# A change to a kernel

A Trainium2 kernel in Tile. Each change is traced through the code before it is run; then its result is given, and at the end why.

## The inputs

From the reference program:

~~~python
D_MODEL = 1024
BATCH = 1
SEQ = 512
DEPTH = 1
CHUNK = 64
DN_HEADS = 8
DN_HEAD_DIM = 128
DN_WIDTH = DN_HEADS * DN_HEAD_DIM
DN_CONV = 4
CM_WIDTH = D_MODEL
CM_KERNEL = 31
N_BRANCH = 2
FFN_HIDDEN = -(-8 * D_MODEL // (3 * 256)) * 256
EPS = 1e-6
SPLITS = (DN_WIDTH, 2 * DN_WIDTH, 3 * DN_WIDTH, 4 * DN_WIDTH,
          4 * DN_WIDTH + DN_HEADS, 4 * DN_WIDTH + 2 * DN_HEADS,
          4 * DN_WIDTH + 2 * DN_HEADS + 2 * CM_WIDTH)
IN_COLS = 4 * DN_WIDTH + 2 * DN_HEADS + 2 * CM_WIDTH + N_BRANCH * D_MODEL
kernel_name = "hybrid_gdn_conformer_gated_block"
_drawn_inputs = setup_inputs
def setup_inputs(seed: int = 0) -> dict:
    key = jax.random.key(seed)
    ks = jax.random.split(key, 24)
    L = DEPTH
    nrm = lambda k, shape, fan_in: jax.random.normal(k, shape, jnp.float32) * (fan_in ** -0.5)
    gain = lambda k, shape: 1.0 + 0.02 * jax.random.normal(k, shape, jnp.float32)
    small = lambda k, shape: 0.01 * jax.random.normal(k, shape, jnp.float32)
    dt = jnp.exp(jax.random.uniform(ks[7], (L, DN_HEADS), jnp.float32, np.log(1e-3), np.log(1e-1)))
    return {
        "x": jax.random.normal(ks[0], (BATCH, SEQ, D_MODEL), jnp.float32),
        "norm1_w": gain(ks[1], (L, D_MODEL)),
        "w_in": nrm(ks[2], (L, D_MODEL, IN_COLS), D_MODEL),
        "b_glu": small(ks[3], (L, 2 * CM_WIDTH)),
        "b_gates": small(ks[4], (L, N_BRANCH * D_MODEL)),
        "dn_conv_w": nrm(ks[5], (L, DN_CONV, 3 * DN_WIDTH), DN_CONV),
        "dn_A_log": jnp.log(jax.random.uniform(ks[6], (L, DN_HEADS), jnp.float32, 1.0, 16.0)),
        "dn_dt_bias": dt + jnp.log(-jnp.expm1(-dt)),
        "dn_norm_w": gain(ks[8], (L, DN_HEAD_DIM)),
        "dn_w_o": nrm(ks[9], (L, DN_WIDTH, D_MODEL), DN_WIDTH),
        "cm_dw_w": nrm(ks[10], (L, CM_KERNEL, CM_WIDTH), CM_KERNEL),
        "cm_dw_b": small(ks[11], (L, CM_WIDTH)),
        "cm_ln_w": gain(ks[12], (L, CM_WIDTH)),
        "cm_ln_b": small(ks[13], (L, CM_WIDTH)),
        "cm_w_pw2": nrm(ks[14], (L, CM_WIDTH, D_MODEL), CM_WIDTH),
        "cm_b_pw2": small(ks[15], (L, D_MODEL)),
        "w_out": nrm(ks[16], (L, D_MODEL, D_MODEL), D_MODEL),
        "norm2_w": gain(ks[17], (L, D_MODEL)),
        "ffn_w_gate_up": nrm(ks[18], (L, D_MODEL, 2 * FFN_HIDDEN), D_MODEL),
        "ffn_w_down": nrm(ks[19], (L, FFN_HIDDEN, D_MODEL), FFN_HIDDEN),
        "norm_f_w": gain(ks[20], (D_MODEL,)),
    }
def setup_inputs(seed=0):
    import zlib
    import numpy as np
    out = dict(_drawn_inputs(seed))
    spreads = {}
    factors = {'norm1_w': 3.893,
     'b_glu': 62.169,
     'b_gates': 23.287,
     'dn_norm_w': 33.151,
     'cm_dw_b': 44.884,
     'cm_ln_w': 57.648,
     'cm_ln_b': 200.0,
     'cm_b_pw2': 185.964,
     'norm2_w': 12.751,
     'norm_f_w': 25.656}
    for name, (base, spread) in spreads.items():
        noise = np.random.default_rng([zlib.crc32(name.encode()), seed]).standard_normal(out[name].shape)
        drawn = base * np.exp(spread * noise) if base else spread * noise
        out[name] = __import__('jax').numpy.asarray(drawn.astype(out[name].dtype))
    for name, factor in factors.items():
        out[name] = (out[name] * factor).astype(out[name].dtype)
    return out
~~~

## The kernel

This version passes the check below.

~~~python
from contextlib import ExitStack
import concourse.bass as bass
from concourse import mybir
from concourse._compat import with_exitstack
F32 = mybir.dt.float32
F32R = mybir.dt.float32r
I32 = mybir.dt.int32
AF = mybir.ActivationFunctionType
ALU = mybir.AluOpType
PSUM = bass.MemoryType.PSUM
DRAM = bass.MemoryType.DRAM
P = 128
T = 512
NT = 4
D = 1024
KD = 8
H = 8
FF = 22
OFF = 1600
EPS = 1e-6
@with_exitstack
def block_kernel(ctx, tc, a):
    nc = tc.nc
    V, S, G, PE = nc.vector, nc.scalar, nc.gpsimd, nc.tensor
    base = ctx.enter_context(tc.tile_pool(name="base", bufs=1))
    wp = ctx.enter_context(tc.tile_pool(name="wp", bufs=3))
    dram = ctx.enter_context(tc.tile_pool(name="scr", bufs=2, space=DRAM))
    def load(name, shape, eng=None):
        t = base.tile(shape, F32, name=name)
        (eng or nc.gpsimd).dma_start(t, a[name])
        return t
    cst = load("cst", [P, 7, P], nc.scalar)
    ident, tri, suf, mid, ones, neg, idc = (cst[:, i, :] for i in range(7))
    vec = load("vec", [P, 90], nc.scalar)
    b_glu, b_gate = vec[:, 16:32], vec[:, 32:48]
    dw_b, ln_w, ln_b, b_pw2 = vec[:, 48:56], vec[:, 56:64], vec[:, 64:72], vec[:, 72:80]
    dnw = vec[:, 80:81]
    rowp = load("rowp", [P, 2, H], nc.scalar)
    c4w = load("c4w", [P, 24, 4])
    c31w = load("c31w", [P, KD, 31])
    half = base.tile([P, 1], F32, name="half")
    V.memset(half, -0.5)
    epsc = base.tile([P, 1], F32, name="epsc")
    V.memset(epsc, EPS)
    hh = base.tile([P, KD, T], F32R, name="hh")
    hl = base.tile([P, KD, T], F32R, name="hl")
    def unit(ap):
        raw = wp.tile([P, 1024], F32, name="raw")
        nc.sync.dma_start(raw, ap)
        hi = wp.tile([P, 1024], F32R, name="whi")
        S.activation(hi, raw, AF.Copy)
        lo = wp.tile([P, 1024], F32R, name="wlo")
        V.tensor_tensor(out=lo, in0=raw, in1=hi.bitcast(F32), op=ALU.subtract)
        return hi, lo
    def split3(ps, wt, xh, xl, first, last, mv=False):
        wh, wl = wt
        terms = ((wh, xh), (wh, xl), (wl, xh))
        for i, (w, m) in enumerate(terms):
            l, r = (m, w) if mv else (w, m)
            PE.matmul(ps, l, r, start=first and i == 0, stop=last and i == 2)
    def col_tile(ps, ap, xh, xl):
        hi, lo = unit(ap)
        for k in range(KD):
            s = slice(k * P, (k + 1) * P)
            split3(ps, (hi[:, s], lo[:, s]), xh[:, k, :], xl[:, k, :], k == 0, k == KD - 1)
    def rms_transposed(xt, w, ps_pool, tag, tmp):
        ss = tmp.tile([P, NT], F32, name="rms_ss", bufs=1)
        for n in range(NT):
            sq = tmp.tile([P, D], F32, name="rms_sq", bufs=1)
            S.activation(sq, xt[:, n, :], AF.Square, accum_out=ss[:, n:n + 1])
            rs = tmp.tile([P, 2], F32, name="rms_rs")
            G.tensor_scalar(out=rs[:, 0:1], in0=ss[:, n:n + 1], scalar1=1.0 / D, scalar2=EPS,
                            op0=ALU.mult, op1=ALU.add)
            G.tensor_tensor(out=rs[:, 1:2], in0=rs[:, 0:1], in1=half, op=ALU.pow)
            xs = tmp.tile([P, D], F32, name="rms_xs")
            V.scalar_tensor_tensor(out=xs, in0=xt[:, n, :], scalar=rs[:, 1:2], in1=w, op0=ALU.mult, op1=ALU.mult)
            ts = slice(n * P, (n + 1) * P)
            for j in range(2):
                ps = ps_pool.tile([P, 4, P], F32, name=tag)
                for c in range(4):
                    k = 4 * j + c
                    PE.transpose(ps[:, c, :], xs[:, k * P:(k + 1) * P], ident)
                k4 = slice(4 * j, 4 * j + 4)
                S.activation(hh[:, k4, ts], ps, AF.Copy)
                V.tensor_tensor(out=hl[:, k4, ts], in0=ps, in1=hh[:, k4, ts].bitcast(F32), op=ALU.subtract)
    def rsqrt(x, y, t):
        V.tensor_scalar(out=y.bitcast(I32), in0=x.bitcast(I32), scalar1=-0.5, scalar2=1597463007.0,
                        op0=ALU.mult, op1=ALU.add)
        for _ in range(3):
            V.tensor_tensor(out=t, in0=y, in1=y, op=ALU.mult)
            V.scalar_tensor_tensor(out=t, in0=t, scalar=-0.5, in1=x, op0=ALU.mult, op1=ALU.mult)
            V.scalar_tensor_tensor(out=y, in0=t, scalar=1.5, in1=y, op0=ALU.add, op1=ALU.mult)
    pa_ = ctx.enter_context(tc.tile_pool(name="pA", bufs=1))
    oh = pa_.tile([P, KD, T], F32R, name="A")
    keep = ctx.enter_context(ExitStack())
    kp = keep.enter_context(tc.tile_pool(name="keep", bufs=1))
    ol = kp.tile([P, KD, T], F32R, name="ol")
    cv = [kp.tile([P, T], F32, name="cv", bufs=KD) for _ in range(KD)]
    tp = keep.enter_context(tc.tile_pool(name="tp", bufs=2))
    psm = keep.enter_context(tc.tile_pool(name="psm", bufs=3, space=PSUM))
    ph1 = ctx.enter_context(ExitStack())
    psg = ph1.enter_context(tc.tile_pool(name="psg", bufs=2, space=PSUM))
    psb = ph1.enter_context(tc.tile_pool(name="psb", bufs=1, space=PSUM))
    pst = ph1.enter_context(tc.tile_pool(name="pst", bufs=2, space=PSUM))
    dtd = dram.tile([H, P, NT, P], F32, name="dtd", bufs=1)
    with tc.tile_pool(name="st", bufs=2) as st:
        xt = st.tile([P, NT, D], F32, name="xt", bufs=1)
        for n in range(NT):
            nc.sync.dma_start(xt[:, n, :], a["x"][n])
        nw = st.tile([P, D], F32, name="nw", bufs=1)
        nc.scalar.dma_start(nw, a["n1w"].partition_broadcast(P))
        rms_transposed(xt, nw, psg, "g", st)
        wb = st.tile([P, KD, 16], F32, name="wb", bufs=1)
        nc.scalar.dma_start(wb, a["wba"])
        wbh = st.tile([P, KD, 16], F32R, name="wbh", bufs=1)
        V.tensor_copy(out=wbh, in_=wb)
        wbl = st.tile([P, KD, 16], F32R, name="wbl", bufs=1)
        V.tensor_tensor(out=wbl, in0=wb, in1=wbh.bitcast(F32), op=ALU.subtract)
        ps = psm.tile([P, T], F32, name="mm")
        for k in range(KD):
            split3(ps[0:16, :], (wbh[:, k, :], wbl[:, k, :]), hh[:, k, :], hl[:, k, :], k == 0, k == KD - 1)
        ba = st.tile([16, T], F32, name="ba", bufs=1)
        S.activation(ba, ps[0:16, :], AF.Copy)
        bap = psg.tile([P, 4, P], F32, name="g")
        for n in range(NT):
            PE.transpose(bap[:, n, 0:16], ba[:, n * P:(n + 1) * P], ident[0:16, 0:16])
        sm = base.tile([P, 6, NT, H], F32, name="sm")
        beta, nbeta, kdf, egc, negc, egl = (sm[:, i] for i in range(6))
        sw = st.tile([P, 6, NT, H], F32, name="sw", bufs=1)
        ax, t0, sp, u, g, mc = (sw[:, i] for i in range(6))
        S.activation(beta, bap[:, :, 0:8], AF.Sigmoid)
        V.tensor_scalar(out=nbeta, in0=beta, scalar1=-1.0, scalar2=None, op0=ALU.mult)
        V.tensor_tensor(out=ax, in0=bap[:, :, 8:16],
                        in1=rowp[:, 1:2, :].broadcast_to([P, NT, H]), op=ALU.add)
        nea = st.tile([P, H], F32, name="nea", bufs=1)
        S.activation(nea, rowp[:, 0, :], AF.Exp)
        V.tensor_scalar(out=nea, in0=nea, scalar1=-1.0, scalar2=None, op0=ALU.mult)
        V.tensor_scalar(out=t0, in0=ax, scalar1=-1.0, scalar2=None, op0=ALU.mult)
        V.tensor_tensor(out=t0, in0=t0, in1=ax, op=ALU.min)
        S.activation(t0, t0, AF.Exp)
        V.tensor_scalar(out=u, in0=t0, scalar1=1.0, scalar2=None, op0=ALU.add)
        S.activation(sp, u, AF.Ln)
        V.scalar_tensor_tensor(out=t0, in0=u, scalar=-1.0, in1=t0, op0=ALU.add, op1=ALU.subtract)
        V.reciprocal(out=u, in_=u)
        V.tensor_tensor(out=t0, in0=t0, in1=u, op=ALU.mult)
        V.tensor_tensor(out=sp, in0=sp, in1=t0, op=ALU.subtract)
        V.scalar_tensor_tensor(out=sp, in0=ax, scalar=0.0, in1=sp, op0=ALU.max, op1=ALU.add)
        V.tensor_tensor(out=g, in0=sp, in1=nea.rearrange("p (a h) -> p a h", a=1).broadcast_to([P, NT, H]),
                        op=ALU.mult)
        gps = psg.tile([P, 4, P], F32, name="g")
        fl = lambda t: t.rearrange("p n h -> p (n h)")
        for i, m in enumerate((tri, suf, ones, mid)):
            PE.matmul(gps[:, i, 0:32], m, fl(g), start=True, stop=True)
        S.activation(fl(egc), gps[:, 0, 0:32], AF.Exp)
        S.activation(fl(kdf), gps[:, 1, 0:32], AF.Exp)
        S.activation(fl(egl), gps[:, 2, 0:32], AF.Exp)
        V.tensor_scalar(out=negc, in0=egc, scalar1=-1.0, scalar2=None, op0=ALU.mult)
        V.tensor_copy(out=fl(mc), in_=gps[:, 3, 0:32])
        for h in range(H):
            ps = psg.tile([P, 4, P], F32, name="g")
            dd = st.tile([P, NT, P], F32, name="dd")
            for n in range(NT):
                PE.matmul(ps[:, n, :], g[:, n, h:h + 1].broadcast_to([P, P]), mid, start=True, stop=True)
            for n in range(NT):
                V.scalar_tensor_tensor(out=dd[:, n, :], in0=ps[:, n, :], scalar=mc[:, n, h:h + 1], in1=neg,
                                       op0=ALU.subtract, op1=ALU.add)
            S.activation(dd, dd, AF.Exp)
            nc.gpsimd.dma_start(dtd[h], dd)
    gp = ph1.enter_context(tc.tile_pool(name="gp", bufs=1))
    Y = gp.tile([P, NT, P], F32, name="Y")
    X = gp.tile([P, NT, P], F32, name="X")
    for t in (X, Y):
        G.memset(t, 0.0)
    def proj(j):
        ps = psm.tile([P, T], F32, name="mm")
        hi, lo = unit(a["win"][j])
        for k in range(KD):
            s = slice(k * P, (k + 1) * P)
            split3(ps, (hi[:, s], lo[:, s]), hh[:, k, :], hl[:, k, :], k == 0, k == KD - 1)
            yield
        return ps
    def conv4(j, name):
        ps = yield from proj(j)
        acc = tp.tile([P, T], F32, name="acc4")
        S.activation(acc, ps, AF.Copy, scale=c4w[:, j, 3:4])
        for k in (2, 1, 0):
            s = 3 - k
            V.scalar_tensor_tensor(out=acc[:, s:], in0=ps[:, :T - s], scalar=c4w[:, j, k:k + 1],
                                   in1=acc[:, s:], op0=ALU.mult, op1=ALU.add)
        o = gp.tile([P, NT, P], F32, name=name, bufs=1 if name == "vT" else 2)
        S.activation(o.rearrange("p n t -> p (n t)"), acc, AF.Silu)
        return o
    def bc(t):
        return t.rearrange("p (n a) -> p n a", a=1).broadcast_to([P, t.shape[1], P])
    def tok(src, pool, tag):
        ps = pool.tile([P, 4, P], F32, name=tag)
        for n in range(NT):
            PE.transpose(ps[:, n, :], src[:, n, :], ident)
        return ps
    def front(h, kT):
        DT = gp.tile([P, NT, P], F32, name="DT")
        nc.sync.dma_start(DT, dtd[h])
        sq = gp.tile([P, P], F32, name="sq")
        ss = gp.tile([P, 9, NT], F32, name="ss", bufs=2)
        ps = tok(kT, psg, "g")
        for n in range(NT):
            S.activation(sq, ps[:, n, :], AF.Square, accum_out=ss[:, 0, n:n + 1])
        kd = gp.tile([P, 3, P], F32, name="kd", bufs=2)
        for n in range(3):
            S.activation(kd[:, n, :], ps[:, n, :], AF.Copy, scale=kdf[:, n, h:h + 1])
        kk, rk, nk, nb2, b2 = ss[:, 3], ss[:, 4], ss[:, 5], ss[:, 6], ss[:, 7]
        V.tensor_scalar(out=kk, in0=ss[:, 0], scalar1=EPS, scalar2=None, op0=ALU.add)
        V.reciprocal(out=rk, in_=kk)
        V.tensor_tensor(out=nb2, in0=rk, in1=nbeta[:, :, h], op=ALU.mult)
        V.tensor_tensor(out=b2, in0=rk, in1=beta[:, :, h], op=ALU.mult)
        ps = psg.tile([P, 4, P], F32, name="g")
        for n in range(NT):
            PE.matmul(ps[:, n, :], kT[:, n, :], kT[:, n, :], start=True, stop=True)
        Un = gp.tile([P, NT, P], F32, name="Un", bufs=2)
        for n in range(NT):
            V.scalar_tensor_tensor(out=Un[:, n, :], in0=ps[:, n, :], scalar=nb2[:, n:n + 1], in1=DT[:, n, :],
                                   op0=ALU.mult, op1=ALU.mult)
        cp = gp.tile([P, NT, 32], F32, name="cp")
        for b in range(4):
            b32 = slice(32 * b, 32 * b + 32)
            S.copy(out=cp[b32], in_=Un[b32, :, b32])
        sc1 = dram.tile([4, 32, NT, 32], F32, name="sc1")
        sc2 = dram.tile([4, 32, NT, 16], F32, name="sc2")
        nc.sync.dma_start(sc1.rearrange("b k n c -> (b k) n c"), cp)
        nc.sync.dma_start(sc2.rearrange("b k n c -> (b k) n c"), cp[:, :, 16:32])
        U1 = gp.tile([P, 16, NT, 32], F32, name="U1")
        U2 = gp.tile([P, 16, NT, 16], F32, name="U2")
        for b in range(4):
            b32 = slice(32 * b, 32 * b + 32)
            nc.sync.dma_start(U1[b32].rearrange("p k n c -> p (k n c)"),
                              sc1[b, 0:16].rearrange("k n c -> (k n c)").partition_broadcast(32))
            nc.sync.dma_start(U2[b32].rearrange("p k n c -> p (k n c)"),
                              sc2[b, 16:32].rearrange("k n c -> (k n c)").partition_broadcast(32))
        y = gp.tile([P, NT, 32], F32, name="y", bufs=2)
        S.copy(out=y, in_=idc.rearrange("p (n c) -> p n c", n=NT))
        for k in range(31):
            w = 31 - k
            uk = U1[:, k, :, k + 1:] if k < 16 else U2[:, k - 16, :, k - 15:]
            tm = gp.tile([P, NT, 32], F32, name="ytm")
            G.tensor_tensor(out=tm[:, :, 0:w], in0=uk, in1=y[:, :, k:k + 1].broadcast_to([P, NT, w]), op=ALU.mult)
            G.tensor_tensor(out=y[:, :, k + 1:], in0=y[:, :, k + 1:], in1=tm[:, :, 0:w], op=ALU.add)
        return DT, ss, sq, kd, b2, Un, y
    def front2(kT, qT, vT, DT, ss, sq):
        kk, rk, nk = ss[:, 3], ss[:, 4], ss[:, 5]
        rsqrt(kk, rk, ss[:, 8])
        V.tensor_tensor(out=nk, in0=kk, in1=rk, op=ALU.mult)
        ps = tok(vT, psg, "g")
        Vp = gp.tile([P, NT, P], F32, name="Vp", bufs=2)
        V.tensor_tensor(out=Vp, in0=ps, in1=bc(nk), op=ALU.mult)
        ps = psg.tile([P, 4, P], F32, name="g")
        for n in range(NT):
            PE.matmul(ps[:, n, :], kT[:, n, :], qT[:, n, :], start=True, stop=True)
        at = gp.tile([P, NT, P], F32, name="at", bufs=2)
        V.tensor_tensor(out=at, in0=ps, in1=DT, op=ALU.mult)
        ps = tok(qT, psg, "g")
        for n in range(NT):
            S.activation(sq, ps[:, n, :], AF.Square, accum_out=ss[:, 1, n:n + 1])
        return Vp, at
    def back(h, kT, qT, ss, kd, b2, Un, Vp, at, y, zs):
        sq = gp.tile([P, P], F32, name="sqb")
        xc = gp.tile([P, NT, 32], F32, name="xc")
        V.transpose(out=xc.rearrange("p n c -> p (n c)"), in_=y.rearrange("p n c -> p (n c)"))
        if h:
            for t, r, c in ((Y, (0, 64), (64, 128)), (Y, (0, 32), (32, 64)), (Y, (64, 96), (96, 128)),
                            (X, (32, 64), (0, 32)), (X, (96, 128), (64, 96))):
                V.memset(t[r[0]:r[1], :, c[0]:c[1]], 0.0)
        for b in range(4):
            b32 = slice(32 * b, 32 * b + 32)
            V.tensor_copy(out=X[b32, :, b32], in_=xc[b32])
            S.copy(out=Y[b32, :, b32], in_=y[b32])
        def merge():
            ps = psb.tile([P, 4, P], F32, name="b")
            for n in range(NT):
                PE.matmul(ps[:, n, :], Un[:, n, :], X[:, n, :], start=True, stop=True)
            Q = gp.tile([P, NT, P], F32, name="Q")
            S.activation(Q, ps, AF.Copy)
            step(3)
            ps = psb.tile([P, 4, P], F32, name="b")
            for n in range(NT):
                PE.matmul(ps[:, n, :], Q[:, n, :], Y[:, n, :], start=True, stop=True)
            return ps
        ps = merge()
        step(1)
        for b in (0, 2):
            r, c = slice(32 * b, 32 * b + 32), slice(32 * b + 32, 32 * b + 64)
            V.tensor_copy(out=Y[r, :, c], in_=ps[r, :, c])
            for n in range(NT):
                V.transpose(out=X[c, n, r], in_=Y[r, n, c])
        step(4)
        ps = merge()
        V.tensor_copy(out=Y[0:64, :, 64:128], in_=ps[0:64, :, 64:128])
        step(2)
        o = gp.tile([P, NT, P], F32, name="o", bufs=2)
        Sp = None
        for n in range(NT):
            pp = pst.tile([P, P], F32, name="sp", bufs=1)
            ps = pst.tile([P, 4, P], F32, name="st", bufs=1)
            if n == 0:
                R = Vp[:, 0, :]
            else:
                PE.matmul(pp, kT[:, n, :], Sp, start=True, stop=True)
                R = gp.tile([P, P], F32, name="R", bufs=2)
                V.scalar_tensor_tensor(out=R, in0=pp, scalar=negc[:, n, h:h + 1], in1=Vp[:, n, :],
                                       op0=ALU.mult, op1=ALU.add)
                step(1)
                PE.matmul(ps[:, 2, :], qT[:, n, :], Sp, start=True, stop=True)
                step(2)
            PE.matmul(ps[:, 1, :], Y[:, n, :], R, start=True, stop=True)
            w = gp.tile([P, P], F32, name="w", bufs=2)
            S.activation(w, ps[:, 1, :], AF.Copy, scale=b2[:, n:n + 1])
            step(3)
            if n < NT - 1:
                PE.matmul(pp, kd[:, n, :], w, start=True, stop=True)
                Sn = gp.tile([P, P], F32, name="S", bufs=2)
                if n == 0:
                    V.tensor_copy(out=Sn, in_=pp)
                else:
                    V.scalar_tensor_tensor(out=Sn, in0=Sp, scalar=egl[:, n, h:h + 1], in1=pp,
                                           op0=ALU.mult, op1=ALU.add)
            PE.matmul(ps[:, 3, :], at[:, n, :], w, start=True, stop=True)
            if n == 0:
                S.activation(o[:, 0, :], ps[:, 3, :], AF.Copy)
            else:
                Ae = gp.tile([P, P], F32, name="Ae", bufs=2)
                S.activation(Ae, ps[:, 2, :], AF.Copy, scale=egc[:, n, h:h + 1])
                V.tensor_tensor(out=o[:, n, :], in0=ps[:, 3, :], in1=Ae, op=ALU.add)
            S.activation(sq, o[:, n, :], AF.Square, accum_out=ss[:, 2, n:n + 1])
            if n < NT - 1:
                Sp = Sn
                step(3)
        V.tensor_scalar(out=ss[:, 3], in0=ss[:, 1], scalar1=EPS, scalar2=EPS * 128.0, op0=ALU.add, op1=ALU.mult)
        V.scalar_tensor_tensor(out=ss[:, 3], in0=ss[:, 2], scalar=1.0 / 128.0, in1=ss[:, 3],
                               op0=ALU.mult, op1=ALU.add)
        rsqrt(ss[:, 3], ss[:, 4], ss[:, 8])
        for n in range(NT):
            S.activation(o[:, n, :], o[:, n, :], AF.Copy, scale=ss[:, 4, n:n + 1])
        return h, o, zs
    def finish(h, o, zs):
        ps = tok(o, psb, "b")
        V.scalar_tensor_tensor(out=zs, in0=ps.rearrange("p n t -> p (n t)"), scalar=dnw,
                               in1=zs, op0=ALU.mult, op1=ALU.mult)
        S.activation(oh[:, h, :], zs, AF.Copy)
        V.tensor_tensor(out=ol[:, h, :], in0=zs, in1=oh[:, h, :].bitcast(F32), op=ALU.subtract)
    def glu(i):
        pb = yield from proj(40 + i)
        sg = tp.tile([P, T], F32, name="sg")
        S.activation(sg, pb, AF.Sigmoid, bias=b_glu[:, 8 + i:9 + i])
        pa = yield from proj(32 + i)
        c = tp.tile([P, T + 30], F32, name="c", bufs=3)
        V.memset(c[:, 0:30], 0.0)
        V.scalar_tensor_tensor(out=c[:, 30:], in0=pa, scalar=b_glu[:, i:i + 1], in1=sg, op0=ALU.add, op1=ALU.mult)
        cs.append(c)
    sacc = tp.tile([P, T], F32, name="sacc", bufs=1)
    def conv31(i, c):
        acc = cv[i]
        S.activation(acc, c[:, 0:T], AF.Identity, scale=c31w[:, i, 0:1], bias=dw_b[:, i:i + 1])
        for k in range(1, 31):
            V.scalar_tensor_tensor(out=acc, in0=c[:, k:k + T], scalar=c31w[:, i, k:k + 1], in1=acc,
                                   op0=ALU.mult, op1=ALU.add)
        if i == 1:
            V.tensor_tensor(out=sacc, in0=cv[0], in1=cv[1], op=ALU.add)
        elif i > 1:
            V.tensor_tensor(out=sacc, in0=sacc, in1=cv[i], op=ALU.add)
    sgd = [dram.tile([P, T], F32, name="sgd", bufs=16) for _ in range(16)]
    def gate(i):
        ps = yield from proj(48 + i)
        sg = tp.tile([P, T], F32, name="sg")
        S.activation(sg, ps, AF.Sigmoid, bias=b_gate[:, i:i + 1])
        nc.sync.dma_start(sgd[i], sg)
    def ln_mean():
        ps = psm.tile([P, T], F32, name="mm")
        PE.matmul(ps, ones, sacc, start=True, stop=True)
        mu = tp.tile([P, T], F32, name="pa", bufs=1)
        S.activation(mu, ps, AF.Copy, scale=1.0 / D)
        vacc = tp.tile([P, T], F32, name="sacc", bufs=1)
        for i in range(KD):
            V.tensor_tensor(out=cv[i], in0=cv[i], in1=mu, op=ALU.subtract)
            if i == 0:
                S.activation(vacc, cv[i], AF.Square)
            else:
                sq2 = tp.tile([P, T], F32, name="acc4")
                S.activation(sq2, cv[i], AF.Square)
                G.tensor_tensor(out=vacc, in0=vacc, in1=sq2, op=ALU.add)
        return vacc
    def ln_norm(vacc):
        ps = psm.tile([P, T], F32, name="mm")
        PE.matmul(ps, ones, vacc, start=True, stop=True)
        rstd = tp.tile([P, T], F32, name="pa", bufs=1)
        S.activation(rstd, ps, AF.Sqrt, scale=1.0 / D, bias=epsc)
        V.reciprocal(out=rstd, in_=rstd)
        for i in range(KD):
            V.tensor_tensor(out=cv[i], in0=cv[i], in1=rstd, op=ALU.mult)
            S.activation(cv[i], cv[i], AF.Silu, scale=ln_w[:, i:i + 1], bias=ln_b[:, i:i + 1])
    cs = []
    queue = []
    def step(n):
        while n and queue:
            try:
                next(queue[0])
                n -= 1
            except StopIteration:
                queue.pop(0)
    def head(h, done):
        k_ = yield from conv4(8 + h, "kT")
        q_ = yield from conv4(h, "qT")
        v = conv4(16 + h, "vT")
        for _ in range(2):
            next(v)
            yield
        DT, ss, sq, kd, b2, Un, y = front(h, k_)
        v_ = yield from v
        pz = yield from proj(24 + h)
        z_ = tp.tile([P, T], F32, name="zs", bufs=3)
        S.activation(z_, pz, AF.Silu)
        if ended:
            finish(*ended.pop(0))
        Vp, at = front2(k_, q_, v_, DT, ss, sq)
        done.append((h, k_, q_, ss, kd, b2, Un, Vp, at, y, z_))
    done, ended = [], []
    ng = nglu = nconv = 0
    for h in range(H + 1):
        ready = len(cs)
        if h < H:
            queue.append(head(h, done))
            for _ in range(2 if h == 0 else 1):
                if nglu < KD:
                    queue.append(glu(nglu))
                    nglu += 1
            if h > 1:
                queue.append(gate(ng))
                ng += 1
        else:
            while ng < 13:
                queue.append(gate(ng))
                ng += 1
        step(8)
        if h:
            ended.append(back(*done[h - 1]))
        step(-1)
        prio = tc.cur_priority
        tc.cur_priority = prio + OFF
        while nconv < ready:
            conv31(nconv, cs[nconv])
            nconv += 1
        tc.cur_priority = prio
    for e in ended:
        finish(*e)
    vacc = ln_mean()
    for i in range(ng, 16):
        queue.append(gate(i))
    step(-1)
    ph1.close()
    ph2 = ctx.enter_context(ExitStack())
    mp = ph2.enter_context(tc.tile_pool(name="mp", bufs=2))
    psw = ph2.enter_context(tc.tile_pool(name="psw", bufs=5, space=PSUM))
    def gate_of(i):
        sg = mp.tile([P, T], F32, name="gsl", bufs=2)
        nc.sync.dma_start(sg, sgd[i])
        return sg
    mas = []
    for j in range(KD):
        if j == 3:
            ln_norm(vacc)
        ps = psm.tile([P, T], F32, name="mm")
        col_tile(ps, a["wo"][j], oh, ol)
        ma = mp.tile([P, T], F32, name="ma", bufs=KD + 1)
        V.tensor_tensor(out=ma, in0=ps, in1=gate_of(j), op=ALU.mult)
        mas.append(ma)
    yh = mp.tile([P, KD, T], F32R, name="yh", bufs=1)
    yl = mp.tile([P, KD, T], F32R, name="yl", bufs=1)
    for i in range(KD):
        S.activation(yh[:, i, :], cv[i], AF.Copy)
        V.tensor_tensor(out=yl[:, i, :], in0=cv[i], in1=yh[:, i, :].bitcast(F32), op=ALU.subtract)
    mh, ml = [], []
    y1 = pa_.tile([P, NT, D], F32, name="A")
    for n in range(NT):
        nc.sync.dma_start(y1[:, n, :], a["x"][n])
    for j in range(KD):
        ps = psm.tile([P, T], F32, name="mm")
        col_tile(ps, a["wpw"][j], yh, yl)
        mb = tp.tile([P, T], F32, name="acc4")
        V.scalar_tensor_tensor(out=mb, in0=ps, scalar=b_pw2[:, j:j + 1], in1=gate_of(8 + j), op0=ALU.add, op1=ALU.mult)
        V.tensor_tensor(out=mb, in0=mb, in1=mas[j], op=ALU.add)
        mh.append(mp.tile([P, T], F32R, name="ma", bufs=KD + 1))
        ml.append(kp.tile([P, T], F32R, name="cv", bufs=KD))
        S.activation(mh[j], mb, AF.Copy)
        V.tensor_tensor(out=ml[j], in0=mb, in1=mh[j].bitcast(F32), op=ALU.subtract)
    def tok_mm(pool, tag, wname, kts, xh, xl, add, dst):
        for hf in range(2):
            acc = [pool.tile([P, T], F32, name=tag) for _ in range(NT)]
            nu, tail = kts // 2, 3 if hf == 1 else 0
            def part(n, kp2, w):
                hi, lo = w
                ts = slice(n * P, (n + 1) * P)
                for kk in range(2):
                    k = 2 * kp2 + kk
                    s = slice(kk * 512, kk * 512 + 512)
                    split3(acc[n], (hi[:, s], lo[:, s]), xh[k][:, ts], xl[k][:, ts],
                           k == 0, k == kts - 1, mv=True)
            for kp2 in range(nu - tail):
                w = unit(a[wname][hf, kp2])
                for n in range(NT):
                    part(n, kp2, w)
            ws = [unit(a[wname][hf, kp2]) for kp2 in range(nu - tail, nu)]
            for n in range(NT):
                for i, w in enumerate(ws):
                    part(n, nu - tail + i, w)
            cs = slice(hf * 512, hf * 512 + 512)
            for n in range(NT):
                V.tensor_tensor(out=dst[:, n, cs], in0=acc[n], in1=add[:, n, cs], op=ALU.add)
    tok_mm(psw, "w", "wout", KD, mh, ml, y1, y1)
    ph2.close()
    keep.close()
    fp = ctx.enter_context(tc.tile_pool(name="fp", bufs=2))
    psf = ctx.enter_context(tc.tile_pool(name="psf", bufs=4, space=PSUM))
    psd = ctx.enter_context(tc.tile_pool(name="psd", bufs=4, space=PSUM))
    nfw = fp.tile([P, D], F32, name="nfw", bufs=1)
    nc.gpsimd.dma_start(nfw, a["nfw"].partition_broadcast(P))
    nw2 = fp.tile([P, D], F32, name="nw2", bufs=1)
    nc.gpsimd.dma_start(nw2, a["n2w"].partition_broadcast(P))
    rms_transposed(y1, nw2, psf, "f", fp)
    fh = [fp.tile([P, T], F32R, name="fh", bufs=FF) for _ in range(FF)]
    fl_ = [fp.tile([P, T], F32R, name="fl", bufs=FF) for _ in range(FF)]
    for f in range(FF):
        pg = psf.tile([P, T], F32, name="f")
        col_tile(pg, a["wgu"][f], hh, hl)
        sg = fp.tile([P, T], F32, name="fsg")
        S.activation(sg, pg, AF.Silu)
        pu = psf.tile([P, T], F32, name="f")
        col_tile(pu, a["wgu"][FF + f], hh, hl)
        fm = fp.tile([P, T], F32, name="fm")
        V.tensor_tensor(out=fm, in0=pu, in1=sg, op=ALU.mult)
        S.activation(fh[f], fm, AF.Copy)
        V.tensor_tensor(out=fl_[f], in0=fm, in1=fh[f].bitcast(F32), op=ALU.subtract)
    tok_mm(psd, "d", "wdn", FF, fh, fl_, y1, y1)
    ss = fp.tile([P, 3, NT], F32, name="fss", bufs=1)
    for n in range(NT):
        sq = fp.tile([P, D], F32, name="rms_sq", bufs=1)
        S.activation(sq, y1[:, n, :], AF.Square, accum_out=ss[:, 0, n:n + 1])
        G.tensor_scalar(out=ss[:, 1, n:n + 1], in0=ss[:, 0, n:n + 1], scalar1=1.0 / D, scalar2=EPS,
                        op0=ALU.mult, op1=ALU.add)
        G.tensor_tensor(out=ss[:, 2, n:n + 1], in0=ss[:, 1, n:n + 1], in1=half, op=ALU.pow)
        ot = fp.tile([P, D], F32, name="rms_xs")
        V.scalar_tensor_tensor(out=ot, in0=y1[:, n, :], scalar=ss[:, 2, n:n + 1], in1=nfw,
                               op0=ALU.mult, op1=ALU.mult)
        nc.sync.dma_start(a["out"][n], ot)
def _layout(i):
    import numpy as np
    f = {k: np.asarray(v) for k, v in i.items()}
    c = np.ascontiguousarray
    col = lambda w: c(w.reshape(w.shape[0] // P, P, w.shape[1] // P, P).transpose(2, 1, 0, 3)
                      .reshape(w.shape[1] // P, P, w.shape[0]))
    row = lambda w: c(w.reshape(w.shape[0] // 256, 2, P, 2, 512).transpose(3, 0, 2, 1, 4)
                      .reshape(2, w.shape[0] // 256, P, 1024))
    pv = lambda v: v.reshape(-1, P).T
    w_in = f["w_in"][0]
    o = {}
    o["x"] = c(f["x"][0].reshape(NT, P, D))
    o["win"] = col(np.concatenate([w_in[:, :4096], w_in[:, 4112:]], axis=1))
    o["wba"] = c(w_in[:, 4096:4112].reshape(KD, P, 16).transpose(1, 0, 2))
    o["wo"] = col(f["dn_w_o"][0])
    o["wpw"] = col(f["cm_w_pw2"][0])
    o["wout"] = row(f["w_out"][0])
    o["wgu"] = col(f["ffn_w_gate_up"][0])
    o["wdn"] = row(f["ffn_w_down"][0])
    o["c4w"] = c(f["dn_conv_w"][0].reshape(4, 24, P).transpose(2, 1, 0))
    o["c31w"] = c(f["cm_dw_w"][0].reshape(31, KD, P).transpose(2, 1, 0))
    pad = np.zeros((P, 9), np.float32)
    o["vec"] = c(np.concatenate(
        [pv(f[k][0]) for k in ("norm1_w", "norm2_w", "b_glu", "b_gates", "cm_dw_b", "cm_ln_w", "cm_ln_b",
                               "cm_b_pw2", "dn_norm_w")] + [pad], axis=1))
    o["rowp"] = c(np.broadcast_to(np.stack([f["dn_A_log"][0], f["dn_dt_bias"][0]]), (P, 2, H)))
    o["n1w"], o["n2w"], o["nfw"] = c(f["norm1_w"][0]), c(f["norm2_w"][0]), c(f["norm_f_w"])
    p, q = np.arange(P)[:, None], np.arange(P)[None, :]
    cst = [p == q, p <= q, p > q,
           ((q >= 64) & (p >= 64) & (p <= q)) * 1.0 - ((q < 64) & (p > q) & (p < 64)) * 1.0,
           np.ones((P, P)), (p > q) * -1e30, (p % 32) == (q % 32)]
    o["cst"] = c(np.stack([np.asarray(m, np.float32) for m in cst], axis=1))
    return o
def kernel(**inputs):
    import numpy as _np
    import concourse.bacc as _bacc
    import concourse.tile as _tile
    from concourse import mybir as _mybir
    from concourse.bass_utils import run_bass_kernel_spmd as _run
    nc = _bacc.Bacc("TRN2", target_bir_lowering=False, num_devices=1)
    arrays, aps = {}, {}
    for name, v in _layout(inputs).items():
        arrays[f"in_{name}_dram"] = v
        aps[name] = nc.dram_tensor(f"in_{name}_dram", v.shape, _mybir.dt.from_np(v.dtype), kind="ExternalInput").ap()
    aps["out"] = nc.dram_tensor("out_0_dram", (NT, P, D), _mybir.dt.float32, kind="ExternalOutput").ap()
    with _tile.TileContext(nc) as tc:
        block_kernel(tc, aps)
    r = _run(nc, [arrays], core_ids=[0])
    return r.results[0]["out_0_dram"].reshape(1, T, D)
~~~

## The check

Each version is built for the chip and then run in the instruction-level simulator with its race detector on. The run must end, and the outputs must be finite and agree with the reference within bounds. A version can fail by a data race, a semaphore race, a deadlock, NaN or inf, wrong values, a read of memory that it has not written, or a refusal by the build. The simulator fills memory that was never written with NaN and refuses most reads of bytes that still belong to an earlier tile. Tile gives a tile its slot at its first write; tiles of one tag take their slots in the order in which the code first writes them, while other ready work may be reordered; a deadlock over slots is found when the kernel is built.

## Change 1, to the kernel above

~~~diff
--- before.py
+++ after.py
@@ -40,6 +40,8 @@
     c31w = load("c31w", [P, KD, 31])
     half = base.tile([P, 1], F32, name="half")
     V.memset(half, -0.5)
+    half4 = base.tile([P, NT], F32, name="half4")
+    V.memset(half4, -0.5)
     epsc = base.tile([P, 1], F32, name="epsc")
     V.memset(epsc, EPS)
     hh = base.tile([P, KD, T], F32R, name="hh")
@@ -83,13 +85,6 @@
                 k4 = slice(4 * j, 4 * j + 4)
                 S.activation(hh[:, k4, ts], ps, AF.Copy)
                 V.tensor_tensor(out=hl[:, k4, ts], in0=ps, in1=hh[:, k4, ts].bitcast(F32), op=ALU.subtract)
-    def rsqrt(x, y, t):
-        V.tensor_scalar(out=y.bitcast(I32), in0=x.bitcast(I32), scalar1=-0.5, scalar2=1597463007.0,
-                        op0=ALU.mult, op1=ALU.add)
-        for _ in range(3):
-            V.tensor_tensor(out=t, in0=y, in1=y, op=ALU.mult)
-            V.scalar_tensor_tensor(out=t, in0=t, scalar=-0.5, in1=x, op0=ALU.mult, op1=ALU.mult)
-            V.scalar_tensor_tensor(out=y, in0=t, scalar=1.5, in1=y, op0=ALU.add, op1=ALU.mult)
     pa_ = ctx.enter_context(tc.tile_pool(name="pA", bufs=1))
     oh = pa_.tile([P, KD, T], F32R, name="A")
     keep = ctx.enter_context(ExitStack())
@@ -102,7 +97,7 @@
     psg = ph1.enter_context(tc.tile_pool(name="psg", bufs=2, space=PSUM))
     psb = ph1.enter_context(tc.tile_pool(name="psb", bufs=1, space=PSUM))
     pst = ph1.enter_context(tc.tile_pool(name="pst", bufs=2, space=PSUM))
-    dtd = dram.tile([H, P, NT, P], F32, name="dtd", bufs=1)
+    mrow = dram.tile([H, NT, P], F32, name="mrow", bufs=1)
     with tc.tile_pool(name="st", bufs=2) as st:
         xt = st.tile([P, NT, D], F32, name="xt", bufs=1)
         for n in range(NT):
@@ -124,10 +119,10 @@
         bap = psg.tile([P, 4, P], F32, name="g")
         for n in range(NT):
             PE.transpose(bap[:, n, 0:16], ba[:, n * P:(n + 1) * P], ident[0:16, 0:16])
-        sm = base.tile([P, 6, NT, H], F32, name="sm")
-        beta, nbeta, kdf, egc, negc, egl = (sm[:, i] for i in range(6))
-        sw = st.tile([P, 6, NT, H], F32, name="sw", bufs=1)
-        ax, t0, sp, u, g, mc = (sw[:, i] for i in range(6))
+        sm = base.tile([P, 7, NT, H], F32, name="sm")
+        beta, nbeta, kdf, egc, negc, egl, nmc = (sm[:, i] for i in range(7))
+        sw = st.tile([P, 5, NT, H], F32, name="sw", bufs=1)
+        ax, t0, sp, u, g = (sw[:, i] for i in range(5))
         S.activation(beta, bap[:, :, 0:8], AF.Sigmoid)
         V.tensor_scalar(out=nbeta, in0=beta, scalar1=-1.0, scalar2=None, op0=ALU.mult)
         V.tensor_tensor(out=ax, in0=bap[:, :, 8:16],
@@ -155,21 +150,18 @@
         S.activation(fl(kdf), gps[:, 1, 0:32], AF.Exp)
         S.activation(fl(egl), gps[:, 2, 0:32], AF.Exp)
         V.tensor_scalar(out=negc, in0=egc, scalar1=-1.0, scalar2=None, op0=ALU.mult)
-        V.tensor_copy(out=fl(mc), in_=gps[:, 3, 0:32])
-        for h in range(H):
-            ps = psg.tile([P, 4, P], F32, name="g")
-            dd = st.tile([P, NT, P], F32, name="dd")
-            for n in range(NT):
-                PE.matmul(ps[:, n, :], g[:, n, h:h + 1].broadcast_to([P, P]), mid, start=True, stop=True)
-            for n in range(NT):
-                V.scalar_tensor_tensor(out=dd[:, n, :], in0=ps[:, n, :], scalar=mc[:, n, h:h + 1], in1=neg,
-                                       op0=ALU.subtract, op1=ALU.add)
-            S.activation(dd, dd, AF.Exp)
-            nc.gpsimd.dma_start(dtd[h], dd)
+        V.tensor_scalar(out=fl(nmc), in0=gps[:, 3, 0:32], scalar1=-1.0, scalar2=None, op0=ALU.mult)
+        mps = psg.tile([P, 4, P], F32, name="g")
+        PE.matmul(mps[0:32, 0, :], fl(g), mid, start=True, stop=True)
+        mr = st.tile([32, P], F32, name="mr", bufs=1)
+        S.activation(mr, mps[0:32, 0, :], AF.Copy)
+        for n in range(NT):
+            nc.sync.dma_start(mrow[:, n, :], mr[n * H:(n + 1) * H])
     gp = ph1.enter_context(tc.tile_pool(name="gp", bufs=1))
     Y = gp.tile([P, NT, P], F32, name="Y")
-    X = gp.tile([P, NT, P], F32, name="X")
-    for t in (X, Y):
+    Q = gp.tile([P, NT, P], F32, name="Q")
+    X = gp.tile([64, NT, 64], F32, name="X")
+    for t in (X, Y, Q):
         G.memset(t, 0.0)
     def proj(j):
         ps = psm.tile([P, T], F32, name="mm")
@@ -190,18 +182,23 @@
         o = gp.tile([P, NT, P], F32, name=name, bufs=1 if name == "vT" else 2)
         S.activation(o.rearrange("p n t -> p (n t)"), acc, AF.Silu)
         return o
-    def bc(t):
-        return t.rearrange("p (n a) -> p n a", a=1).broadcast_to([P, t.shape[1], P])
     def tok(src, pool, tag):
         ps = pool.tile([P, 4, P], F32, name=tag)
         for n in range(NT):
             PE.transpose(ps[:, n, :], src[:, n, :], ident)
         return ps
-    def front(h, kT):
+    def decay(h):
         DT = gp.tile([P, NT, P], F32, name="DT")
-        nc.sync.dma_start(DT, dtd[h])
+        nc.sync.dma_start(DT.rearrange("p n t -> p (n t)"),
+                          mrow[h].rearrange("n t -> (n t)").partition_broadcast(P))
+        G.tensor_tensor(out=DT, in0=DT, in1=neg.rearrange("p (a t) -> p a t", a=1).broadcast_to([P, NT, P]),
+                        op=ALU.add)
+        for n in range(NT):
+            S.activation(DT[:, n, :], DT[:, n, :], AF.Exp, bias=nmc[:, n, h:h + 1])
+        return DT
+    def front(h, kT, DT):
         sq = gp.tile([P, P], F32, name="sq")
-        ss = gp.tile([P, 9, NT], F32, name="ss", bufs=2)
+        ss = gp.tile([P, 8, NT], F32, name="ss", bufs=2)
         ps = tok(kT, psg, "g")
         for n in range(NT):
             S.activation(sq, ps[:, n, :], AF.Square, accum_out=ss[:, 0, n:n + 1])
@@ -211,6 +208,8 @@
         kk, rk, nk, nb2, b2 = ss[:, 3], ss[:, 4], ss[:, 5], ss[:, 6], ss[:, 7]
         V.tensor_scalar(out=kk, in0=ss[:, 0], scalar1=EPS, scalar2=None, op0=ALU.add)
         V.reciprocal(out=rk, in_=kk)
+        G.tensor_tensor(out=nk, in0=kk, in1=half4, op=ALU.pow)
+        G.tensor_tensor(out=nk, in0=nk, in1=kk, op=ALU.mult)
         V.tensor_tensor(out=nb2, in0=rk, in1=nbeta[:, :, h], op=ALU.mult)
         V.tensor_tensor(out=b2, in0=rk, in1=beta[:, :, h], op=ALU.mult)
         ps = psg.tile([P, 4, P], F32, name="g")
@@ -218,8 +217,8 @@
             PE.matmul(ps[:, n, :], kT[:, n, :], kT[:, n, :], start=True, stop=True)
         Un = gp.tile([P, NT, P], F32, name="Un", bufs=2)
         for n in range(NT):
-            V.scalar_tensor_tensor(out=Un[:, n, :], in0=ps[:, n, :], scalar=nb2[:, n:n + 1], in1=DT[:, n, :],
-                                   op0=ALU.mult, op1=ALU.mult)
+            S.activation(Un[:, n, :], ps[:, n, :], AF.Copy, scale=nb2[:, n:n + 1])
+        V.tensor_tensor(out=Un, in0=Un, in1=DT, op=ALU.mult)
         cp = gp.tile([P, NT, 32], F32, name="cp")
         for b in range(4):
             b32 = slice(32 * b, 32 * b + 32)
@@ -244,56 +243,65 @@
             tm = gp.tile([P, NT, 32], F32, name="ytm")
             G.tensor_tensor(out=tm[:, :, 0:w], in0=uk, in1=y[:, :, k:k + 1].broadcast_to([P, NT, w]), op=ALU.mult)
             G.tensor_tensor(out=y[:, :, k + 1:], in0=y[:, :, k + 1:], in1=tm[:, :, 0:w], op=ALU.add)
-        return DT, ss, sq, kd, b2, Un, y
-    def front2(kT, qT, vT, DT, ss, sq):
-        kk, rk, nk = ss[:, 3], ss[:, 4], ss[:, 5]
-        rsqrt(kk, rk, ss[:, 8])
-        V.tensor_tensor(out=nk, in0=kk, in1=rk, op=ALU.mult)
+        return ss, kd, b2, Un, y
+    def front2(kT, qT, vT, DT, ss):
+        nk = ss[:, 5]
         ps = tok(vT, psg, "g")
         Vp = gp.tile([P, NT, P], F32, name="Vp", bufs=2)
-        V.tensor_tensor(out=Vp, in0=ps, in1=bc(nk), op=ALU.mult)
+        for n in range(NT):
+            S.activation(Vp[:, n, :], ps[:, n, :], AF.Copy, scale=nk[:, n:n + 1])
         ps = psg.tile([P, 4, P], F32, name="g")
         for n in range(NT):
             PE.matmul(ps[:, n, :], kT[:, n, :], qT[:, n, :], start=True, stop=True)
         at = gp.tile([P, NT, P], F32, name="at", bufs=2)
         V.tensor_tensor(out=at, in0=ps, in1=DT, op=ALU.mult)
-        ps = tok(qT, psg, "g")
-        for n in range(NT):
-            S.activation(sq, ps[:, n, :], AF.Square, accum_out=ss[:, 1, n:n + 1])
+        qq = gp.tile([P, NT, P], F32, name="qq")
+        S.activation(qq, qT, AF.Square)
+        ps = psg.tile([P, 4, P], F32, name="g")
+        for n in range(NT):
+            PE.matmul(ps[:, n, 0:1], qq[:, n, :], ones[:, 0:1], start=True, stop=True)
+        S.activation(ss[:, 1], ps[:, :, 0], AF.Copy)
         return Vp, at
     def back(h, kT, qT, ss, kd, b2, Un, Vp, at, y, zs):
         sq = gp.tile([P, P], F32, name="sqb")
         xc = gp.tile([P, NT, 32], F32, name="xc")
         V.transpose(out=xc.rearrange("p n c -> p (n c)"), in_=y.rearrange("p n c -> p (n c)"))
-        if h:
-            for t, r, c in ((Y, (0, 64), (64, 128)), (Y, (0, 32), (32, 64)), (Y, (64, 96), (96, 128)),
-                            (X, (32, 64), (0, 32)), (X, (96, 128), (64, 96))):
-                V.memset(t[r[0]:r[1], :, c[0]:c[1]], 0.0)
         for b in range(4):
             b32 = slice(32 * b, 32 * b + 32)
+            S.copy(out=Y[b32, :, b32], in_=y[b32])
+        for b in range(2):
+            b32 = slice(32 * b, 32 * b + 32)
             V.tensor_copy(out=X[b32, :, b32], in_=xc[b32])
-            S.copy(out=Y[b32, :, b32], in_=y[b32])
-        def merge():
-            ps = psb.tile([P, 4, P], F32, name="b")
-            for n in range(NT):
-                PE.matmul(ps[:, n, :], Un[:, n, :], X[:, n, :], start=True, stop=True)
-            Q = gp.tile([P, NT, P], F32, name="Q")
-            S.activation(Q, ps, AF.Copy)
-            step(3)
-            ps = psb.tile([P, 4, P], F32, name="b")
-            for n in range(NT):
-                PE.matmul(ps[:, n, :], Q[:, n, :], Y[:, n, :], start=True, stop=True)
-            return ps
-        ps = merge()
+        ps = psb.tile([P, 4, P], F32, name="b")
+        for n in range(NT):
+            for i in range(2):
+                r = slice(64 * i, 64 * i + 32)
+                PE.matmul(ps[:, n, 32 * i:32 * i + 32], Un[r, n, :], xc[r, n, :], start=True, stop=True)
+        for i in range(2):
+            c = slice(64 * i + 32, 64 * i + 64)
+            S.activation(Q[c, :, 64 * i:64 * i + 32], ps[c, :, 32 * i:32 * i + 32], AF.Copy)
+        step(3)
+        ps = psb.tile([P, 4, P], F32, name="b")
+        for n in range(NT):
+            for i in range(2):
+                c = slice(64 * i + 32, 64 * i + 64)
+                PE.matmul(ps[:, n, 32 * i:32 * i + 32], Q[c, n, :], y[c, n, :], start=True, stop=True)
         step(1)
-        for b in (0, 2):
-            r, c = slice(32 * b, 32 * b + 32), slice(32 * b + 32, 32 * b + 64)
-            V.tensor_copy(out=Y[r, :, c], in_=ps[r, :, c])
-            for n in range(NT):
-                V.transpose(out=X[c, n, r], in_=Y[r, n, c])
+        for i in range(2):
+            r, c = slice(64 * i, 64 * i + 32), slice(64 * i + 32, 64 * i + 64)
+            V.tensor_copy(out=Y[r, :, c], in_=ps[r, :, 32 * i:32 * i + 32])
+        for n in range(NT):
+            V.transpose(out=X[32:64, n, 0:32], in_=Y[0:32, n, 32:64])
         step(4)
-        ps = merge()
-        V.tensor_copy(out=Y[0:64, :, 64:128], in_=ps[0:64, :, 64:128])
+        ps = psb.tile([P, 4, P], F32, name="b")
+        for n in range(NT):
+            PE.matmul(ps[:, n, 0:64], Un[0:64, n, :], X[:, n, :], start=True, stop=True)
+        S.activation(Q[64:128, :, 0:64], ps[64:128, :, 0:64], AF.Copy)
+        step(3)
+        ps = psb.tile([P, 4, P], F32, name="b")
+        for n in range(NT):
+            PE.matmul(ps[:, n, 0:64], Q[64:128, n, :], Y[64:128, n, 64:128], start=True, stop=True)
+        V.tensor_copy(out=Y[0:64, :, 64:128], in_=ps[0:64, :, 0:64])
         step(2)
         o = gp.tile([P, NT, P], F32, name="o", bufs=2)
         Sp = None
@@ -318,7 +326,7 @@
                 PE.matmul(pp, kd[:, n, :], w, start=True, stop=True)
                 Sn = gp.tile([P, P], F32, name="S", bufs=2)
                 if n == 0:
-                    V.tensor_copy(out=Sn, in_=pp)
+                    S.activation(Sn, pp, AF.Copy)
                 else:
                     V.scalar_tensor_tensor(out=Sn, in0=Sp, scalar=egl[:, n, h:h + 1], in1=pp,
                                            op0=ALU.mult, op1=ALU.add)
@@ -336,7 +344,7 @@
         V.tensor_scalar(out=ss[:, 3], in0=ss[:, 1], scalar1=EPS, scalar2=EPS * 128.0, op0=ALU.add, op1=ALU.mult)
         V.scalar_tensor_tensor(out=ss[:, 3], in0=ss[:, 2], scalar=1.0 / 128.0, in1=ss[:, 3],
                                op0=ALU.mult, op1=ALU.add)
-        rsqrt(ss[:, 3], ss[:, 4], ss[:, 8])
+        G.tensor_tensor(out=ss[:, 4], in0=ss[:, 3], in1=half4, op=ALU.pow)
         for n in range(NT):
             S.activation(o[:, n, :], o[:, n, :], AF.Copy, scale=ss[:, 4, n:n + 1])
         return h, o, zs
@@ -406,20 +414,21 @@
             except StopIteration:
                 queue.pop(0)
     def head(h, done):
+        DT = decay(h)
         k_ = yield from conv4(8 + h, "kT")
         q_ = yield from conv4(h, "qT")
         v = conv4(16 + h, "vT")
         for _ in range(2):
             next(v)
             yield
-        DT, ss, sq, kd, b2, Un, y = front(h, k_)
+        ss, kd, b2, Un, y = front(h, k_, DT)
         v_ = yield from v
         pz = yield from proj(24 + h)
         z_ = tp.tile([P, T], F32, name="zs", bufs=3)
         S.activation(z_, pz, AF.Silu)
         if ended:
             finish(*ended.pop(0))
-        Vp, at = front2(k_, q_, v_, DT, ss, sq)
+        Vp, at = front2(k_, q_, v_, DT, ss)
         done.append((h, k_, q_, ss, kd, b2, Un, Vp, at, y, z_))
     done, ended = [], []
     ng = nglu = nconv = 0
~~~

### Trace

1. Hunks in order.
- a. `half4` [P,4] is added, memset to -0.5.
- b. `rsqrt` is removed.
- c. `dtd` becomes `mrow`, DRAM [H,NT,P].
- d. `sm` gains `nmc`; `sw` loses `mc`.
- e. The `dd` loop is replaced by `nmc`, one matmul into `mps` (tag "g"), `mr` [32,P] and four DMAs into `mrow`. `Q` becomes persistent and zeroed; `X` shrinks to [64,NT,64].
- f. `bc` is removed; `decay` builds `DT` by broadcast DMA, GpSimd add and Exp; `ss` has 8 rows.
- g. `nk` comes from a GpSimd pow and multiply in `front`.
- h. `Un` comes from a ScalarE scale and a VectorE multiply.
- i. `front2` scales `Vp` on ScalarE and sums q squares by matmul. `back` drops the memsets and rewrites the merges with partition-sliced matmuls into tag "b".
- j. `Sn` copy moves to ScalarE.
- k. The final `rsqrt` becomes a GpSimd pow.
- l. `head` calls `decay` first.

2. `mrow`. `mps[0:32,0,:]` = `fl(g)`ᵀ·`mid`, so row n*8+h, column q holds Σ_p g[p,n,h]·mid[p,q]. That is the row the old broadcast matmul produced. `mr[n*H:(n+1)*H]` goes to `mrow[:, n, :]`: rows 0-7 for n=0, rows 24-31 for n=3. All 8×4×128 elements are written before `decay` reads `mrow[h]`, 512 contiguous floats.

3. `decay`. Old: exp((row − mc) + neg). New: exp(row + neg + nmc) with `nmc` = −mc. Masked entries sit near −1e30 and give 0; the rest differ only by rounding. `nmc` lives in `sm` of pool `base`, so it outlives `st`. `DT` has one slot: head h+1 writes it after `front2` of head h, its last reader, because `step(-1)` drains the queue in each trip. The GpSimd operands are all SBUF.

4. `nk` = kk^-0.5 · kk = sqrt(kk), as before. `rk` stays the reciprocal for `nb2` and `b2`, and `front2` no longer overwrites it. Rows 0-7 of `ss` are used and `ss[:, 8]` goes with `rsqrt`. In hunk k, `ss[:,4]` = `ss[:,3]`^-0.5 with a positive base, shapes [P,4] on both inputs.

5. `Un`: a scale per partition, then a multiply by `DT`, gives the same products; `Vp` takes the scale per partition alone, as before. The q sums: `qq[:, n, :]`ᵀ·`ones[:, 0:1]` gives per token the sum over d of q². Each `start=True` clears bits only, so columns 0, 128, 256, 384 keep their data, and `ps[:, :, 0]` reads exactly those four written columns. All four matmuls use partitions 0-127, one row tile.

6. First merge, values. For i=0, `Un[0:32,n,:]`ᵀ·`xc[0:32,n,:]` fills columns 0:32, and `Q[32:64,:,0:32]` takes partitions 32-63. For i=1, rows 64-95 fill columns 32:64, and `Q[96:128,:,64:96]` takes partitions 96-127. Only written columns are read. With Q = U01ᵀ·y0ᵀ, the second product on partitions 0-31 is y0·U01·y1, the same block the old merge copied to `Y[0:32,:,32:64]`.

7. Stale `Q` without the memsets? From h=1 on, `Q[64:128,:,0:64]` holds the previous head's third product. The second matmul with i=1 reads `Q[96:128,n,:]`, so stale columns 0:64 reach output partitions 0-63 of columns 32:64. The copy reads `ps[64:96,:,32:64]` only, which comes from the fresh columns 64:96. In the fourth matmul, `Q[96:128,:,64:96]` only feeds output partitions 64-95, and `ps[0:64,:,0:64]` is what is copied. Stale data never reaches a read value.

8. Stale `Y` and `X`? The second matmul now reads `y`, not `Y`. `Y[64:128,n,64:128]` has fresh diagonal blocks, a fresh `[64:96, 96:128]` block and a lower block still zero from the memset. `X[0:32,:,32:64]` stays zero and `X[32:64,:,0:32]` is rewritten before the third matmul. The removed memsets carried no wait that is still needed.

9. PSUM bank of the first merge. `ps` is [P,4,P] fp32, 2048 bytes, one bank. Issue order on TensorE:
- n=0, i=0: operands start at partition 0, K=32, output partitions 0-127, columns 0:32.
- n=0, i=1: operands start at partition 64, same bank, output partitions 0-127, columns 32:64.
- n=1, i=0: back to partition 0, columns 128:160; the alternation runs to n=3, columns 416:448.
The row of a tile position follows the operands' start partition, so these are row tiles 0 and 64. Both write all four quadrants of one bank, since `Un[r,n,:]` has 128 columns.

10. Is anything between them? The two writes touch disjoint bytes, neither reads the other's result, and no instruction of another engine lies between. Tile gives two TensorE instructions queue order only. The Trainium skill, "TensorE: Matmul & The Clock Gate", states that matmuls start and end in program order, but that those on distinct row groups run concurrently, a few nanoseconds apart. Program order therefore does not keep them apart in time. The Trainium skill, "PSUM — Partial Sum Buffer", states that different row tiles may not access one bank at once, that software must synchronise them, and that two such writes into one bank and quadrant raise the collision error at four or more fp32 columns. These have 32 columns each. The pair is an unordered bank conflict, met at h=0.

11. Did the earlier kernel contain such a pair? Its merges used `Un[:, n, :]` and `Q[:, n, :]` from partition 0 with K=128, and the `ba` transposes all start at partition 0. The mixed row tiles in one bank are new.

12. Second merge: row tiles at 32 and 96 alternate in one bank, the same conflict again. A start at 96 is among the positions 0/32/64/96, and both operands start together (`Q[c]`, `y[c]`). Whether the builder accepts an fp32 matmul at row 96 is not in the printed lines. The third product uses row 0 only and the fourth row 64 only; a ScalarE read and a new tile in the one slot of tag "b" separate them.

13. Space and slots. `X` drops from 2048 to 1024 bytes per partition, `qq` adds 2048, `Q` is unchanged and the ninth `ss` row goes, so growth is about 1 KiB. PSUM tags are unchanged. Tag "b" has one slot, and `finish` inside a `step` takes it only between a tile's last read and the next allocation, except at `step(1)`, where the live `ps` is read afterwards. That position matches the old `step(1)` after `merge`, and at most 8+3+1 steps have run by then, short of the 32 projection steps before `finish`.

14. Weighing. The values and the reads of persistent tiles close in steps 2 to 8. The fault that remains is the pair `PE.matmul(ps[:, n, 32 * i:32 * i + 32], Un[r, n, :], xc[r, n, :], ...)` from row tiles 0 and 64 into one bank with queue order only, present on every schedule at the first head. A refusal of the sliced matmuls by the build would come earlier, but no printed line shows one. The forecast is a PSUM bank conflict reported as a data race.

Verdict before the run: it fails with a data race (chance of passing: 14 in 100).

### Result

The version failed with a data race.

~~~text
PsumBankConflict: PSUM bank conflict (core 0): PE WRITE(b_816) and the earlier PE WRITE(b_816) both use PSUM bank 5, partitions 0-31, and nothing orders them: the earlier instruction is PE instruction #325 and engine PE is only synchronized with PE instructions through #301. PSUM collision: two Tensor Engine matmuls from different row tiles (stationary operands at SBUF partitions 0 and 64, tiling mode 32x128) write the same PSUM bank quadrant (partitions 0-127 and 0-127) without ordering. The PE array runs different row tiles of one tiling mode concurrently; on trn2 this is NRT error 1004 (PSUM_COLLISION) at 4 or more fp32 columns per matmul and silently wrong sums at 1-2 columns.
Prior Instruction I-817 :  PE Matmult wait:S[DVE_49]>=87 out=[dt.float32@b_816_set:[[512, 128], [1, 32]]] in=[dt.float32@xc_808_set:[[128, 32], [1, 32]], dt.float32@Un_432_set:[[512, 32], [1, 128]]] start_tensor_calc=True stop_tensor_calc=True tile_size=(32, 128) tile_position=(0, 0) 
Current Instruction I-818 :  PE Matmult out=[dt.float32@b_816_set+32:[[512, 128], [1, 32]]] in=[dt.float32@xc_808_set+8192:[[128, 32], [1, 32]], dt.float32@Un_432_set+32768:[[512, 32], [1, 128]]] start_tensor_calc=True stop_tensor_calc=True tile_size=(32, 128) tile_position=(64, 0) 
~~~

## Trying a fix

Steps 9 and 10 found it: I-817 and I-818 are that pair at n=0, stationary partitions 0 and 64, both in `b_816`, PSUM bank 5. Step 12's pair, rows 32 and 96, needs the same cure: one bank per row tile. Tag "st" is idle then.

~~~diff
--- before.py
+++ after.py
@@ -273,22 +273,22 @@
             b32 = slice(32 * b, 32 * b + 32)
             V.tensor_copy(out=X[b32, :, b32], in_=xc[b32])
-        ps = psb.tile([P, 4, P], F32, name="b")
+        ps = (psb.tile([P, 4, P], F32, name="b"), pst.tile([P, 4, P], F32, name="st", bufs=1))
         for n in range(NT):
             for i in range(2):
                 r = slice(64 * i, 64 * i + 32)
-                PE.matmul(ps[:, n, 32 * i:32 * i + 32], Un[r, n, :], xc[r, n, :], start=True, stop=True)
+                PE.matmul(ps[i][:, n, 32 * i:32 * i + 32], Un[r, n, :], xc[r, n, :], start=True, stop=True)
         for i in range(2):
             c = slice(64 * i + 32, 64 * i + 64)
-            S.activation(Q[c, :, 64 * i:64 * i + 32], ps[c, :, 32 * i:32 * i + 32], AF.Copy)
+            S.activation(Q[c, :, 64 * i:64 * i + 32], ps[i][c, :, 32 * i:32 * i + 32], AF.Copy)
         step(3)
-        ps = psb.tile([P, 4, P], F32, name="b")
+        ps = (psb.tile([P, 4, P], F32, name="b"), pst.tile([P, 4, P], F32, name="st", bufs=1))
         for n in range(NT):
             for i in range(2):
                 c = slice(64 * i + 32, 64 * i + 64)
-                PE.matmul(ps[:, n, 32 * i:32 * i + 32], Q[c, n, :], y[c, n, :], start=True, stop=True)
+                PE.matmul(ps[i][:, n, 32 * i:32 * i + 32], Q[c, n, :], y[c, n, :], start=True, stop=True)
         step(1)
         for i in range(2):
             r, c = slice(64 * i, 64 * i + 32), slice(64 * i + 32, 64 * i + 64)
-            V.tensor_copy(out=Y[r, :, c], in_=ps[r, :, 32 * i:32 * i + 32])
+            V.tensor_copy(out=Y[r, :, c], in_=ps[i][r, :, 32 * i:32 * i + 32])
         for n in range(NT):
             V.transpose(out=X[32:64, n, 0:32], in_=Y[0:32, n, 32:64])
~~~

Each live tile now takes matmuls of one row tile, and a slot passes on only after ScalarE or VectorE has read it. PSUM stays at eight banks: tags "mm" 3, "g" 2, "b", "sp" and "st" 1 each. Tag "st" is otherwise used only in the later chunk loop, so no cycle over slots appears. The remaining risk is a second fault that the early stop hid, such as a wrong value in the merges; the hand check makes it small. Chance of passing: 85 in 100.

The patched version passed the check.

The pass confirms that the patched version builds, ends without a race and meets the bounds; it was not run on a chip. The patch cures the fault: each bank takes one row tile at a time, and a read by ScalarE or VectorE comes before the next. The `i` = 1 matmuls of the first merge now also wait for the earlier head's last reads of tag "st", so they can no longer overlap the end of that head's chunk loop. Tag "sp" was another place, four times 32 columns fit its 128. Neither merge's patch was tested alone, so the need for the second is not proven by a run.

## Why change 1 failed

The deciding rule, from the Trainium skill, "PSUM — Partial Sum Buffer": different row tiles of one tiling mode may not write one bank and quadrant unordered, whatever their columns. On a chip the pair gives error 1004 from 4 fp32 columns; these have 32, so a chip is harmed too. The earlier kernel was protected because its matmuls into "b" all started at partition 0 with K=128, one row tile.

The trace in hindsight. Steps 9 and 10 decided it. The doubt in steps 12 and 14 is settled: the build accepted the sliced matmuls, row 96 included, since the simulator ran. Step 13 left the space total open and leaned on the old `step(1)` position; neither build raised a space refusal or a slot deadlock. The pass of the patched version, which keeps the sliced products and the single `Q`, bears out the value claims of steps 6 to 8 within the check's bounds. The second conflict of step 12 was mended before any run could report it.

To carry over. When a change slices matmul operands by partition, list each matmul's operand start partition, PSUM bank and output quadrants. Two matmuls from different row tiles of one tiling mode must not write one bank and quadrant with only queue order between them, even at disjoint columns.
